# A change to a kernel

A Trainium2 kernel in Tile. Each change is traced through the code before it is run; then its result is given, and at the end why.

## The inputs

From the reference program:

~~~python
D_MODEL = 1024
BATCH = 1
SEQ = 256
DEPTH = 1
HG_HEADS = 4
HG_KDIM = 128
HG_VDIM = 128
HG_KWIDTH = HG_HEADS * HG_KDIM
HG_WIDTH = HG_HEADS * HG_VDIM
DA_HEADS = 4
DA_HEAD_DIM = 64
DA_WIDTH = DA_HEADS * 2 * DA_HEAD_DIM
MIX_WIDTH = HG_WIDTH + DA_WIDTH
IN_SIZES = (HG_KWIDTH, HG_KWIDTH, HG_WIDTH, HG_WIDTH, DA_WIDTH, DA_WIDTH, DA_WIDTH)
IN_WIDTH = sum(IN_SIZES)
D_FF = -(-8 * D_MODEL // (3 * 256)) * 256
CHUNK = 64
Q_BLOCK = 128
EPS = 1e-6
N_MOD = 6
GLA_HEADS = 4
GLA_DK = 128
GLA_DV = 256
GLA_QK = GLA_HEADS * GLA_DK
GLA_V = GLA_HEADS * GLA_DV
GLA_GATE_RANK = 16
GLA_GATE_TEMP = 16.0
RET_HEADS = 4
RET_DK = 256
RET_DV = 512
RET_QK = RET_HEADS * RET_DK
RET_V = RET_HEADS * RET_DV
ROPE_BASE = 10000.0
IN_SPLITS = (GLA_QK, GLA_QK, GLA_V, GLA_V, GLA_GATE_RANK, RET_QK, RET_QK, RET_V, RET_V, D_MODEL, D_MODEL)
D_IN = sum(IN_SPLITS)
N_GROUPS = 4
EXPERTS_PER_GROUP = 8
N_EXPERTS = N_GROUPS * EXPERTS_PER_GROUP
TOP_K_IN_GROUP = 2
EXPERT_HIDDEN = 512
def setup_inputs(seed=0):
    out = dict(first_inputs(seed))
    for name, value in second_inputs(seed + 1).items():
        if name != "x":
            out[name + "_2"] = value
    return out
def setup_inputs(seed=0):
    import zlib
    import numpy as np
    out = dict(_drawn_inputs(seed))
    spreads = {}
    factors = {'hgrn_gnorm_w': 3.169,
     'diff_lambda_k1': 5.668,
     'diff_lambda_q2': 5.68,
     'diff_subln_w': 7.13,
     'norm2_w': 5.772,
     'gla_norm_w_2': 11.398,
     'ret_norm_w_2': 11.847,
     'router_group_b_2': 9.086,
     'norm_ffn_w_2': 3.438,
     'router_expert_b_2': 8.0}
    for name, (base, spread) in spreads.items():
        noise = np.random.default_rng([zlib.crc32(name.encode()), seed]).standard_normal(out[name].shape)
        drawn = base * np.exp(spread * noise) if base else spread * noise
        out[name] = __import__('jax').numpy.asarray(drawn.astype(out[name].dtype))
    for name, factor in factors.items():
        out[name] = (out[name] * factor).astype(out[name].dtype)
    return out
~~~

## The kernel

This version passes the check below. Parts that the changes do not touch are left out, as marked.

~~~python
from contextlib import ExitStack
import concourse.bass as bass
import concourse.tile as tile
from concourse import mybir
from concourse._compat import with_exitstack
F32 = mybir.dt.float32
F32R = mybir.dt.float32r
I32 = mybir.dt.int32
AF = mybir.ActivationFunctionType
ALU = mybir.AluOpType
AX = mybir.AxisListType
PSUM = bass.MemoryType.PSUM
EPS = 1e-6
D = 1024
T = 256
DFF = 2816
LEVELS = (32, 16, 8, 4, 2, 1, 0)
NE = 32
# ... lines 19 to 24 stand in the diff
C_IOTA = C_TRI + 128
C_REV = C_IOTA + 64
C_THETA = C_REV + 36
C_RES = C_THETA + 4
C_DIST = C_RES
C_DECAY = C_DIST + 512
C_N = C_DECAY + 1024
def _constants():
    import numpy as np
    c = np.zeros((128, C_N), np.float32)
    i = np.arange(128)
    c[:, C_ID:C_ID + 128] = np.eye(128)
    s, t = i[:, None], i[None, :]
    for n, m in enumerate(LEVELS):
        if m:
            k = (s // (2 * m) == t // (2 * m)) & (s % (2 * m) < m)
            c[:, C_MASK + 64 * n:C_MASK + 64 * (n + 1)] = k[:, i % (2 * m) >= m]
        else:
            c[:, C_MASK + 64 * n:C_MASK + 64 * n + 128] = s == t
    for b in range(2):
        q, k = i[:, None] + 128 * b, np.arange(256)[None, :]
        c[:, C_DIST + 256 * b:C_DIST + 256 * (b + 1)] = np.where(k <= q, (k - q).astype(np.float32), -1e30)
    for h in range(4):
        lg = np.log(1.0 - 2.0 ** (-5.0 - h))
        rel = np.arange(256)[None, :] - i[:, None]
        c[:, C_DECAY + 256 * h:C_DECAY + 256 * (h + 1)] = np.where(rel >= 0, np.exp(lg * np.maximum(rel, 0)) / 16.0, 0.0)
    c[:, C_TRI:C_TRI + 128] = s < t
    c[:, C_IOTA:C_IOTA + 64] = np.arange(64)
    c[:, C_REV:C_REV + 4] = 4 - np.arange(4)
    c[:, C_REV + 4:C_REV + 36] = 32 - np.arange(32)
    f = np.float32
    c[:, C_THETA] = f(1.0) / (f(10000.0) ** np.linspace(0.0, 1.0, 128, dtype=f))
# ... lines 57 to 63 stand in the diff
class Net:
    def __init__(self, ctx, tc, t, out, cap=64, dbg=None):
        self.tc, self.nc, self.t, self.out, self.cap = tc, tc.nc, t, out, cap
        self.dbg = dbg or {}
        ent = ctx.enter_context
        self.const = ent(tc.tile_pool(name="const", bufs=1))
        self.small = ent(tc.tile_pool(name="small", bufs=1))
        self.ps = ent(tc.tile_pool(name="ps", bufs=8, space=PSUM))
        self.st = ent(tc.tile_pool(name="st", bufs=NST))
# ... lines 73 to 75 left out
    def psum(self):
        return self.ps.tile([128, 512], F32, name="acc")[:, :]
    def w4(self, dt=F32, n=1024):
        return self.p4.tile([128, n], dt, name="w4", tag="w4")[:, :]
    def w2(self, dt=F32, n=512):
        return self.p2.tile([128, n], dt, name="w2", tag="w2")[:, :]
    def sm(self, n=4):
        assert n <= 16
        t = self.small.tile([128, 16], F32, name="sm", tag="sm", bufs=24)
        return t[:, :n]
# ... lines 86 to 90 left out
    def split_w(self, src, shape):
        nc = self.nc
        n = shape[0] * shape[1] * (shape[2] if len(shape) > 2 else 1)
        h = self.ph.tile([128, 2048], F32R, name="wh", tag="wh")
        l = self.ph.tile([128, 2048], F32R, name="wl", tag="wl")
# ... lines 96 to 99 left out
        hv, lv = h[:, :n].rearrange(pat, **kw), l[:, :n].rearrange(pat, **kw)
# ... lines 101 to 115 left out
        for _ in range(n):
# ... lines 117 to 121 left out
    def drain(self, g=None):
        while self.bg if g is None else g in self.bg:
            self.pump()
    def unit_b(self, st, x, c0, nk, outs, first, last, rot=False):
        nc = self.nc
        if rot:
            h, l = self.split_w(st.rearrange("p c (e two) -> p c two e", two=2), (nk, 2, 128))
        else:
            h, l = self.split_w(st, (nk, 256))
        for f, o in enumerate(outs):
            for c in range(nk):
                ws = slice(c * 256 + f * 128, c * 256 + (f + 1) * 128)
                nc.tensor.matmul(o, h[:, ws], x.h[c0 + c], start=first and c == 0, stop=False)
                nc.tensor.matmul(o, h[:, ws], x.l[c0 + c], start=False, stop=False)
                nc.tensor.matmul(o, l[:, ws], x.h[c0 + c], start=False, stop=last and c == nk - 1)
    def load_b(self, w, col):
        return self.load(w[:, col:col + 256].rearrange("(c p) n -> p c n", p=128), 8, 256)
    def proj_b(self, w, col, ncol, x, cb, rot=False, rate=1):
        for u in range(ncol // 256):
            st = self.load_b(w, col + 256 * u)
            p = self.psum()
# ... lines 143 to 168 stand in the diff
            for j in range(2):
                c = c0 + j
                for t in ts:
                    xh, xl = x.h[c][:, t * 128:(t + 1) * 128], x.l[c][:, t * 128:(t + 1) * 128]
                    s = [slice(j * 1024 + q * 512, j * 1024 + (q + 1) * 512) for q in range(2)]
                    for q in qs:
                        nc.tensor.matmul(p[t][q], xh, h[:, s[q]], start=c == 0, stop=False)
                        nc.tensor.matmul(p[t][q], xh, l[:, s[q]], start=False, stop=False)
                    for q in qs:
                        nc.tensor.matmul(p[t][q], xl, h[:, s[q]], start=False, stop=c == nk - 1)
        held = []
        for g in range(0, nk, 2):
            st = self.load(w[g * 128:(g + 2) * 128, :].rearrange("(c p) n -> p c n", p=128), 2, 1024)
            h, l = self.split_w(st, (2, 1024))
            if g + 4 >= nk:
                held.append((g, h, l))
# ... lines 185 to 190 stand in the diff
                    block(c0, h, l, (t,), (q,))
                cb(t, q, p[t][q])
    def rstd(self, ss, n, w):
        nc = self.nc
        v, r = self.sm(w), self.sm(w)
        nc.vector.tensor_scalar(v, ss, 1.0 / n, EPS, op0=ALU.mult, op1=ALU.add)
        nc.gpsimd.tensor_tensor(r, v, self.neghalf[:, :w], op=ALU.pow)
        return r
    def square_sum(self, h, junk):
        ss = self.sm(2)
        for q in range(2):
            s = slice(q * 512, (q + 1) * 512)
            self.nc.scalar.activation(junk[:, s], h[:, s], AF.Square, accum_out=ss[:, q:q + 1])
        return ss
    def mean_eps(self, ss, mul=None):
        nc = self.nc
        v = self.sm(1)
# ... lines 208 to 210 left out
        nc.vector.tensor_scalar(v, v, 1.0 / D, EPS, op0=ALU.mult, op1=ALU.add)
# ... lines 212 to 236 left out
    def norm_cols(self, ps, scale, shift=None, x=None, c0=0, c1=8):
        nc = self.nc
        x = x or self.new_xt(8)
        for c in range(c0, c1, 2):
            p = ps[c // 2]
            u = self.w2() if shift is not None else None
            for i in range(2):
                k = c + i
                pi = p[:, i * 256:(i + 1) * 256]
                if shift is None:
                    nc.scalar.activation(x.h[k], pi, AF.Copy, scale=scale(k))
                    nc.vector.scalar_tensor_tensor(x.l[k], pi, scale(k), x.h[k].bitcast(F32), op0=ALU.mult, op1=ALU.subtract)
                else:
                    ui = u[:, i * 256:(i + 1) * 256]
                    nc.scalar.activation(x.h[k], pi, AF.Identity, scale=scale(k), bias=shift(k))
                    nc.vector.tensor_scalar(ui, pi, scale(k), shift(k), op0=ALU.mult, op1=ALU.add)
                    nc.vector.tensor_sub(x.l[k], ui, x.h[k].bitcast(F32))
        return x
    def bcast_row(self, ap, n, dt=F32):
        return bass.AP(tensor=ap.tensor, offset=ap.offset, ap=[[0, 128], [1, n]])
    def setup(self):
# ... lines 258 to 287 stand in the diff
        self.neghalf = self.const.tile([128, 16], F32, name="neghalf")
        nc.vector.memset(self.neghalf, -0.5)
# ... lines 290 to 304 stand in the diff
        nc.scalar.activation(s, self.c("c", 0, 8), AF.Silu)
        self.spad = self.const.tile([128, 8, 32], F32, name="spad")
        nc.vector.memset(self.spad, 0.0)
        nc.vector.tensor_copy(self.spad[:, :, 0:1], s[:, :, None])
        self.modc = self.const.tile([128, 4, 8], F32, name="modc")
        self.a1 = self.const.tile([128, 8], F32, name="a1")
        self.modn = {}
    def gate_tile(self, part):
        g = self.w4()
        a = self.t["b_ada"]
        self.nc.sync.dma_start(g, bass.AP(tensor=a.tensor, offset=a.offset + part * 1024, ap=[[0, 128], [1, 1024]]))
        self.modn[part] = g
    def ada01(self, half):
        nc, t = self.nc, self.t
        ms = []
        for part in (1, 0):
            c0 = part * 1024 + half * 512
            p = self.psum()
            for k in range(2):
                st = self.load(t["w_ada"][0, k * 512:(k + 1) * 512, c0:c0 + 512].rearrange("(c p) n -> p c n", p=128), 4, 512)
                for j in range(4):
                    nc.tensor.matmul(p[32 * j:32 * (j + 1), :], self.spad[:, 4 * k + j, :], st[:, j, :],
                                     start=k == 0, stop=k == 1, tile_position=(0, 32 * j))
            m = self.w2()
            nc.scalar.activation(m, p, AF.Copy)
            ms.append((part, m))
        yield
        q = self.psum()
# ... lines 333 to 338 stand in the diff
                nc.vector.scalar_tensor_tensor(self.a1[:, s], self.modc[:, 1, s], 1.0, self.c("norm1_w", half * 4, 4), op0=ALU.add, op1=ALU.mult)
        yield
    def ada(self, part):
        nc, t = self.nc, self.t
        col = {0: 0, 1: 1, 3: 2, 4: 3}
        if part in (2, 5):
            self.gate_tile(part)
        late = None
        for half in range(2):
            c0 = part * 1024 + half * 512
            hs = slice(half * 512, (half + 1) * 512)
            p = self.psum()
            for k in range(2):
                st = self.load(t["w_ada"][0, k * 512:(k + 1) * 512, c0:c0 + 512].rearrange("(c p) n -> p c n", p=128), 4, 512)
                for j in range(4):
                    nc.tensor.matmul(p[32 * j:32 * (j + 1), :], self.spad[:, 4 * k + j, :], st[:, j, :],
                                     start=k == 0, stop=k == 1, tile_position=(0, 32 * j))
            m = self.w2()
            nc.scalar.activation(m, p, AF.Copy)
            yield
            def finish(m=m, hs=hs, half=half):
                q = self.psum()
                if part in (2, 5):
                    g = self.modn[part]
                    nc.tensor.matmul(q, self.ones, m, start=True, stop=True)
                    nc.vector.tensor_add(g[:, hs], g[:, hs], q)
                else:
# ... lines 366 to 372 stand in the diff
        late()
    def decay_scores(self, q, k, b, es, out):
        nc = self.nc
        f = lambda a, n: a.rearrange("p (b i) -> p b i", i=n)
        at = [self.w2() for _ in range(2)]
        out += at
        for a in at:
            nc.gpsimd.memset(a, 0.0)
        gk, gq = self.w4(), self.w4()
        b64 = f(b, 64)
        nc.vector.tensor_sub(f(gk, 64), b64, b64[:, :, 63:64].to_broadcast([128, 16, 64]))
        nc.scalar.activation(gk, gk, AF.Exp, scale=-es)
        nc.scalar.activation(gq, b, AF.Exp, scale=es)
        eb = self.sm(16)
        nc.scalar.activation(eb, b64[:, :, 63], AF.Exp, scale=es)
        nc.vector.tensor_mul(gk, gk, k)
        yield
        nc.vector.tensor_mul(gq, gq, q)
        sx = self.w2()
        g3 = lambda a, h, c: a[:, h * 256 + c * 64:h * 256 + (c + 1) * 64]
        for h in range(4):
            nc.vector.tensor_scalar(sx[:, h * 64:(h + 1) * 64], g3(gk, h, 0), eb[:, h * 4 + 1:h * 4 + 2], None, op0=ALU.mult)
# ... lines 395 to 426 left out
        for n, m in enumerate(LEVELS):
            nxt = factors(LEVELS[n + 1]) if n + 1 < len(LEVELS) else None
# ... lines 429 to 431 left out
            for i in range(2):
                if p is None or not m:
                    p = self.psum()
                for h in range(4):
                    o = i * 256 + h * 64 if m else h * 128
                    for half in range(2):
# ... lines 438 to 444 left out
                        nc.tensor.matmul(p[half * 64:(half + 1) * 64, o:o + w], left, right, start=True, stop=True,
                                         tile_position=(0, 64 * half))
# ... lines 447 to 466 left out
    def gated(self, ps, nh, gate):
        nc = self.nc
        per = nh // len(ps)
        dv = 512 // per
        ss = self.sm(nh)
        for b, p in enumerate(ps):
            sq = self.w2()
            nc.scalar.activation(sq, p, AF.Square)
            nc.vector.tensor_reduce(ss[:, b * per:(b + 1) * per], sq.rearrange("p (h v) -> p h v", h=per), axis=AX.X, op=ALU.add)
        r = self.rstd(ss, dv, nh)
        ys = []
        for b, p in enumerate(ps):
            y = self.w2()
            if gate is None:
                nc.vector.tensor_mul(y.rearrange("p (h v) -> p h v", h=per), p.rearrange("p (h v) -> p h v", h=per),
                                     r[:, b * per:(b + 1) * per, None].to_broadcast([128, per, dv]))
            else:
                for h in range(per):
                    s = slice(h * dv, (h + 1) * dv)
                    nc.vector.scalar_tensor_tensor(y[:, s], p[:, s], r[:, b * per + h:b * per + h + 1], gate(b)[:, s],
                                                   op0=ALU.mult, op1=ALU.mult)
            ys.append(y)
        return ys
    def to_xt(self, y, w, dst, c0, i):
        nc = self.nc
        n = w.shape[1]
        p = self.psum()
        for j in range(4):
            nc.tensor.transpose(p[:, j * 128:(j + 1) * 128], y[:, j * 128:(j + 1) * 128], self.ident)
        v = lambda a: a.rearrange("p (c t) -> p c t", c=4)
        hi, lo = [v(a)[:, :, i * 128:(i + 1) * 128] for a in (dst.h4[c0 // 4], dst.l4[c0 // 4])]
        if n <= 2:
            for j in range(n):
                e = slice(j, 4, n)
                nc.scalar.activation(hi[:, e, :], v(p)[:, e, :], AF.Copy, scale=w[:, j:j + 1])
                nc.vector.scalar_tensor_tensor(lo[:, e, :], v(p)[:, e, :], w[:, j:j + 1], hi[:, e, :].bitcast(F32),
                                               op0=ALU.mult, op1=ALU.subtract)
        else:
# ... lines 505 to 513 stand in the diff
            x.l4.append(l)
            for j in range(4):
                x.add(h[:, j * 256:(j + 1) * 256], l[:, j * 256:(j + 1) * 256])
        return x
# ... lines 518 to 536 stand in the diff
        def on_f(i, p):
            s = slice(i * 512, (i + 1) * 512)
            nc.scalar.activation(f[:, s], p, AF.Sigmoid)
            for j in range(2):
                hd = 2 * i + j
                s = slice(hd * 256, (hd + 1) * 256)
                nc.vector.tensor_scalar(f[:, s], f[:, s], olb[:, hd:hd + 1], lb[:, hd:hd + 1], op0=ALU.mult, op1=ALU.add)
# ... lines 544 to 563 stand in the diff
        for half in range(2):
            for _ in cols:
                break
# ... lines 567 to 580 stand in the diff
                    if not n:
                        nc.scalar.activation(f, f, AF.Ln)
                        b = self.cumsum(f)
# ... lines 584 to 597 stand in the diff
                for hd in range(4):
                    self.apply_scores(res[:2], res[2], i, hd, o[:, hd * 128:(hd + 1) * 128],
                                      lambda tt, hd=hd: v[:, tt * 512 + hd * 128:tt * 512 + (hd + 1) * 128])
                os.append(o)
# ... lines 602 to 614 stand in the diff
        nc.vector.tensor_reduce(lm[:, 0:2], lv[:, 0:2, :], axis=AX.X, op=ALU.add)
        nc.scalar.activation(lm[:, 2:4], lm[:, 0:2], AF.Exp)
        nc.vector.tensor_sub(lm[:, 4:5], lm[:, 3:4], lm[:, 2:3])
        nc.vector.tensor_scalar(lm[:, 5:6], lm[:, 4:5], 0.2, None, op0=ALU.subtract)
        nlam = self.const.tile([128, 1], F32, name="nlam")
        p = self.psum()
        nc.tensor.matmul(p[:, 0:1], self.ones[0:1, :], lm[:, 5:6], start=True, stop=True)
        nc.vector.tensor_copy(nlam, p[:, 0:1])
# ... lines 623 to 687 stand in the diff
                y = self.w2()
# ... lines 689 to 695 stand in the diff
        nc.vector.scalar_tensor_tensor(a2, self.modc[:, 3, :], 1.0, self.c("norm2_w", 0, 8), op0=ALU.add, op1=ALU.mult)
        g2 = self.ada(5)
        next(g2)
        tr = self.norm_tr(self.norm_rows(h))
        u = self.norm_cols(tr, lambda k_: a2[:, k_:k_ + 1], lambda k_: self.modc[:, 2, k_:k_ + 1])
        self.bg.append(g2)
        ff = XT()
        for g0 in range(0, DFF, 256):
            n = 256
            sg = []
            def on_g(i, p):
                s = self.w2()
                nc.scalar.activation(s, p, AF.Silu)
                sg.append(s)
            def on_u(i, p):
                s = sg[i]
                nc.vector.tensor_mul(s, s, p)
                x = self.w4(F32R)
                self.split_x(x[:, :512], x[:, 512:], s)
                for j in range(2):
                    ff.add(x[:, j * 256:(j + 1) * 256], x[:, 512 + j * 256:512 + (j + 1) * 256])
            self.proj_b(t["w_ffn_gate"][0], g0, n, u, on_g)
# ... lines 718 to 726 left out
        for i in range(2):
# ... lines 728 to 735 left out
            r2 = self.inv_sqrt(self.mean_eps(s2, rr))
# ... lines 737 to 771 left out
    def second(self):
# ... lines 773 to 783 left out
        wh, wl = self.split_w(st, (8, 128))
# ... lines 785 to 793 left out
        for i in range(2):
            p = self.psum()
            z, e = self.w2(), self.w2()
            for j in range(2):
                hd = 2 * i + j
# ... lines 799 to 809 left out
        res, ot = [], []
        def gla():
# ... lines 812 to 816 left out
            for i in range(2):
                os = [self.psum(), self.psum()]
                for hd in range(4):
                    self.apply_scores(res[:2], res[2], i, hd, os[hd // 2][:, (hd % 2) * 256:(hd % 2 + 1) * 256],
                                      lambda tt, hd=hd: v[tt][:, hd * 256:(hd + 1) * 256])
                ys = self.gated(os, 4, lambda b_, i=i: gg[i][:, b_ * 512:(b_ + 1) * 512])
# ... lines 823 to 836 left out
        for base in (3088, 4112):
            tiles = [self.w4(), self.w4()]
# ... lines 839 to 857 left out
        self.drain()
        self.proj_b(t["w_branch_gla_2"][0], 0, 1024, ot[0], mul_ma)
        rv, rg, rt = [], [], self.new_xt4(16)
# ... lines 861 to 872 left out
        def retention():
            a = scores(0)
            yield
            for hd in range(4):
                while len(rg) <= hd:
                    yield
                ys = []
# ... lines 880 to 900 left out
        for hd in range(4):
# ... lines 902 to 910 left out
        self.drain()
# ... lines 912 to 928 left out
    def route(self):
        nc, t = self.nc, self.t
        h = self.h
        const, mo = self.const, self.mo
# ... lines 933 to 982 left out
        V.tensor_tensor(ge, gl, gm.to_broadcast([128, 2, 4]), op=ALU.subtract)
        nc.scalar.activation(ge, ge, AF.Exp)
        V.tensor_reduce(gs, ge, axis=AX.X, op=ALU.add)
# ... lines 986 to 999 left out
        e, w1, w2 = tl(1), tl(1), tl(1)
# ... lines 1001 to 1038 left out
        for half in range(2):
# ... lines 1040 to 1047 left out
    def experts(self):
# ... lines 1049 to 1054 left out
        NR = 4
        for rd in range(NE // NR):
            e0 = rd * NR
# ... lines 1058 to 1074 left out
            for pr in range(NR // 2):
# ... lines 1076 to 1078 left out
                for wname, o in (("expert_w_gate_2", gp), ("expert_w_up_2", up)):
                    ws = [self.load_e(t[wname], e, 8) for e in es]
# ... lines 1081 to 1089 left out
                h4 = hid.rearrange("s (p c) -> s c p", c=4)
# ... lines 1091 to 1094 left out
                ws = [self.load_e(t["expert_w_down_2"], e, 4) for e in es]
# ... lines 1096 to 1117 left out
    def overflow(self):
# ... lines 1119 to 1121 left out
        with tc.If(n > self.cap):
            with tc.tile_pool(name="ov", bufs=1) as ov:
# ... lines 1124 to 1132 left out
                with tc.For_i(0, NE, 1) as e:
# ... lines 1134 to 1145 left out
                    for f in range(4):
                        pg, pu = self.psum(), self.psum()
                        for p, name in ((pg, "expert_w_gate_2"), (pu, "expert_w_up_2")):
                            for c in range(8):
                                w4 = w[name][c // 4].rearrange("p (c m f) -> p c f m", c=4, f=4)
# ... lines 1151 to 1161 left out
    def finish(self):
# ... lines 1163 to 1165 left out
        for i in range(2):
            o = self.tmp.tile([128, 1024], F32, name="fo", tag="t4", bufs=3)
            r = self.row_rstd(self.h[i], o)
            nc.vector.scalar_tensor_tensor(o, self.h[i], r, fw, op0=ALU.mult, op1=ALU.mult)
            (nc.sync, nc.scalar)[i].dma_start(self.out[0, i * 128:(i + 1) * 128, :], o)
    def run(self):
        tc, nc, t = self.tc, self.nc, self.t
        self.h = [self.const.tile([128, 1024], F32, name=f"h{i}") for i in range(2)]
        with tc.tile_pool(name="ph", bufs=3, reuse_waits="tile") as ph, \
                tc.tile_pool(name="p4", bufs=16, reuse_waits="tile") as p4, \
                tc.tile_pool(name="p2", bufs=9, reuse_waits="tile") as p2:
            self.ph, self.p4, self.p2 = ph, p4, p2
            self.bg = []
            self.setup()
            self.ada_setup()
            cols = self.ada01(0)
            next(cols)
            ps = self.norm_tr(self.norm_rows(self.h))
            tr = [self.w2() for _ in ps]
            for i, p in enumerate(ps):
# ... lines 1186 to 1192 stand in the diff
                tc.tile_pool(name="mo", bufs=1, reuse_waits="tile") as mo, \
                tc.tile_pool(name="tmp", bufs=2, reuse_waits="tile") as tmp:
            self.st2, self.mo, self.tmp = st2, mo, tmp
            self.route()
            self.experts()
            self.overflow()
            self.finish()
_INS = ["x", "c", "w_ada", "b_ada", "norm1_w", "w_in", "hgrn_lb_logits", "hgrn_gnorm_w", "diff_lambda_q1",
        "diff_lambda_k1", "diff_lambda_q2", "diff_lambda_k2", "diff_subln_w", "w_out", "norm2_w", "w_ffn_gate",
        "w_ffn_up", "w_ffn_down", "final_norm_w", "positions_2", "norm_mix_w_2", "w_in_2", "gla_gk_up_2",
        "gla_gk_bias_2", "gla_norm_w_2", "w_branch_gla_2", "ret_norm_w_2", "w_branch_ret_2", "w_out_2",
# ... lines 1204 to 1206 left out
def kernel_body(ctx: ExitStack, tc: tile.TileContext, t: dict, out: bass.AP, **kw):
# ... lines 1208 to 1225 left out
~~~

## The check

Each version is built for the chip and then run in the instruction-level simulator with its race detector on. The run must end, and the outputs must be finite and agree with the reference within bounds. A version can fail by a data race, a semaphore race, a deadlock, NaN or inf, wrong values, a read of memory that it has not written, or a refusal by the build. The simulator fills memory that was never written with NaN and refuses most reads of bytes that still belong to an earlier tile. Tile gives a tile its slot at its first write; tiles of one tag take their slots in the order in which the code first writes them, while other ready work may be reordered; a deadlock over slots is found when the kernel is built.

## Change 1, to the kernel above

~~~diff
--- before.py
+++ after.py
@@ -19,6 +19,7 @@
 HID = 512
 NST = 7
 NST2 = 8
+R0, R1, R2, R3, R4 = 2, 2, 2, 2, 2
 C_ID = 0
 C_MASK = 128
 C_TRI = C_MASK + 64 * 6 + 128
@@ -57,7 +58,7 @@
     return c
 class XT:
     def __init__(self):
-        self.h, self.l = [], []
+        self.h, self.l, self.h4, self.l4 = [], [], [], []
     def add(self, h, l):
         self.h.append(h)
         self.l.append(l)
@@ -143,26 +144,29 @@
             self.unit_b(st, x, 0, 8, (p[:, :256], p[:, 256:]), True, True, rot)
             cb(u, p)
             self.pump(rate)
+    def cols_a(self, p, h, l, x, c0):
+        nc = self.nc
+        for j in range(4):
+            c = c0 + j
+            hs, ls = h[:, j * 512:(j + 1) * 512], l[:, j * 512:(j + 1) * 512]
+            for t in range(2):
+                xh, xl = x.h[c][:, t * 128:(t + 1) * 128], x.l[c][:, t * 128:(t + 1) * 128]
+                nc.tensor.matmul(p[t], xh, hs, start=c == 0, stop=False)
+                nc.tensor.matmul(p[t], xh, ls, start=False, stop=False)
+                nc.tensor.matmul(p[t], xl, hs, start=False, stop=c == 7)
     def proj_a(self, w, col, x, cb, rate=1):
         nc = self.nc
         p = [self.psum(), self.psum()]
         for u in range(2):
             st = self.load(w[u * 512:(u + 1) * 512, col:col + 512].rearrange("(c p) n -> p c n", p=128), 4, 512)
             h, l = self.split_w(st, (4, 512))
-            for j in range(4):
-                c = u * 4 + j
-                hs, ls = h[:, j * 512:(j + 1) * 512], l[:, j * 512:(j + 1) * 512]
-                for t in range(2):
-                    xh, xl = x.h[c][:, t * 128:(t + 1) * 128], x.l[c][:, t * 128:(t + 1) * 128]
-                    nc.tensor.matmul(p[t], xh, hs, start=c == 0, stop=False)
-                    nc.tensor.matmul(p[t], xh, ls, start=False, stop=False)
-                    nc.tensor.matmul(p[t], xl, hs, start=False, stop=c == 7)
+            self.cols_a(p, h, l, x, u * 4)
             if not u:
                 self.pump(rate)
         for t in range(2):
             cb(t, p[t])
         self.pump(rate)
-    def rows_a(self, w, nk, x, cb, rate=0):
+    def rows_a(self, w, nk, x, cb, rate=0, before=None):
         nc = self.nc
         p = [[self.psum() for _ in range(2)] for _ in range(2)]
         def block(c0, h, l, ts, qs):
@@ -185,6 +189,7 @@
             else:
                 block(g, h, l, (0, 1), (0, 1))
                 self.pump(rate)
+        before and before()
         for t in range(2):
             for q in range(2):
                 for c0, h, l in held:
@@ -258,30 +263,11 @@
         nc, t = self.nc, self.t
         cst = self.const.tile([128, C_RES], F32, name="cst")
         self.cst = cst
+        self.cols, self.col = self.const.tile([128, 96], F32, name="cols"), {}
         nc.scalar.dma_start(cst[:, :128], t["cst"][:, :128])
-        groups = [[("c", 0, 8), ("norm1_w", 0, 8), ("b_ada", 0, 16)],
-                  [("b_ada", 3072, 16), ("norm2_w", 0, 8), ("hgrn_lb_logits", 0, 8), ("hgrn_gnorm_w", 0, 1),
-                   ("diff_subln_w", 0, 1), ("norm_mix_w_2", 0, 8), ("gla_gk_bias_2", 0, 4), ("gla_norm_w_2", 0, 2),
-                   ("ret_norm_w_2", 0, 16)]]
-        self.col, tiles, n = {}, [], 0
-        for gi, rows in enumerate(groups):
-            rt, r0 = self.w2()[:, :128], 0
-            for name, o, r in rows:
-                a = t[name]
-                nc.scalar.dma_start(rt[r0:r0 + r, :], bass.AP(tensor=a.tensor, offset=a.offset + o, ap=[[128, r], [1, 128]]))
-                self.col.setdefault(name, n + r0 if name != "b_ada" or not gi else None)
-                r0 += r
-            if gi:
-                self.col["b_ada2"] = n
-            tiles.append((rt, n, r0))
-            n += r0
-            if not gi:
-                for i in range(2):
-                    nc.scalar.dma_start(self.h[i], t["x"][0, i * 128:(i + 1) * 128, :])
-        self.lv = self.const.tile([1, 4, 64], F32, name="lv")
-        for i, m in enumerate(("diff_lambda_q1", "diff_lambda_q2", "diff_lambda_k1", "diff_lambda_k2")):
-            nc.scalar.dma_start(self.lv[:, i, :], t[m])
-        nc.scalar.dma_start(cst[:, 128:], t["cst"][:, 128:C_RES])
+        early = self.load_rows(nc.scalar, [("c", 0, 8), ("norm1_w", 0, 8), ("b_ada", 0, 16)])
+        for i in range(2):
+            nc.scalar.dma_start(self.h[i], t["x"][0, i * 128:(i + 1) * 128, :])
         self.ident = cst[:, C_ID:C_ID + 128]
         self.ones = self.const.tile([128, 128], F32, name="ones")
         nc.vector.memset(self.ones, 1.0)
@@ -290,15 +276,35 @@
         self.scanm = self.const.tile([128, 1024], F32, name="scanm")
         nc.gpsimd.memset(self.scanm, 1.0)
         nc.gpsimd.memset(self.scanm.rearrange("p (b i) -> p b i", i=64)[:, :, 0:1], 0.0)
-        self.cols = self.const.tile([128, n], F32, name="cols")
-        def columns(rt, o, r):
-            p = self.psum()
-            nc.tensor.transpose(p[:, :r], rt[:r, :], self.ident[:r, :r])
-            nc.vector.tensor_copy(self.cols[:, o:o + r], p[:, :r])
-        columns(*tiles[0])
-        self.late_columns = lambda: columns(*tiles[1])
+        self.columns(early)
+    def load_rows(self, eng, rows):
+        rt, r0, c0 = self.w2()[:, :128], 0, sum(r for r, _ in self.col.values())
+        for name, o, r in rows:
+            a = self.t[name]
+            eng.dma_start(rt[r0:r0 + r, :], bass.AP(tensor=a.tensor, offset=a.offset + o, ap=[[128, r], [1, 128]]))
+            self.col[name + str(o) if o else name] = (r, c0 + r0)
+            r0 += r
+        return rt, c0, r0
+    def columns(self, rows):
+        nc = self.nc
+        rt, c0, r = rows
+        p = self.psum()
+        nc.tensor.transpose(p[:, :r], rt[:r, :], self.ident[:r, :r])
+        nc.vector.tensor_copy(self.cols[:, c0:c0 + r], p[:, :r])
+    def late_setup(self):
+        nc, t = self.nc, self.t
+        rows = self.load_rows(nc.sync, [
+            ("b_ada", 3072, 16), ("norm2_w", 0, 8), ("hgrn_lb_logits", 0, 8), ("hgrn_gnorm_w", 0, 1),
+            ("diff_subln_w", 0, 1), ("norm_mix_w_2", 0, 8), ("gla_gk_bias_2", 0, 4), ("gla_norm_w_2", 0, 2),
+            ("ret_norm_w_2", 0, 16)])
+        self.lv = self.const.tile([1, 4, 64], F32, name="lv")
+        for i, m in enumerate(("diff_lambda_q1", "diff_lambda_q2", "diff_lambda_k1", "diff_lambda_k2")):
+            nc.sync.dma_start(self.lv[:, i, :], t[m])
+        nc.sync.dma_start(self.cst[:, 128:], t["cst"][:, 128:C_RES])
+        return rows
     def c(self, name, i=0, n=1):
-        return self.cols[:, self.col[name] + i:self.col[name] + i + n]
+        c0 = self.col[name][1] + i
+        return self.cols[:, c0:c0 + n]
     def ada_setup(self):
         nc = self.nc
         s = self.sm(8)
@@ -333,6 +339,7 @@
         for part, m in ms:
             for i in range(4):
                 nc.tensor.matmul(q[:, part * 4 + i:part * 4 + i + 1], m[:, i * 128:(i + 1) * 128], self.ones[:, 0:1], start=True, stop=True)
+        for part, m in ms:
             s = slice(half * 4, (half + 1) * 4)
             nc.vector.tensor_add(self.modc[:, part, s], q[:, part * 4:part * 4 + 4], self.c("b_ada", part * 8 + half * 4, 4))
             if part:
@@ -366,7 +373,7 @@
                     for i in range(4):
                         nc.tensor.matmul(q[:, i:i + 1], m[:, i * 128:(i + 1) * 128], self.ones[:, 0:1], start=True, stop=True)
                     nc.vector.tensor_add(self.modc[:, col[part], half * 4:(half + 1) * 4], q[:, :4],
-                                         self.c("b_ada2", (col[part] - 2) * 8 + half * 4, 4))
+                                         self.c("b_ada3072", (col[part] - 2) * 8 + half * 4, 4))
             if late:
                 late()
             late = finish
@@ -505,9 +512,8 @@
             u = v(self.w2())
             nc.vector.tensor_mul(u, v(p), w[:, :, None].to_broadcast([128, 4, 128]))
             self.split_x(hi, lo, u)
-    def new_xt4(self, nch):
-        x = XT()
-        x.h4, x.l4 = [], []
+    def new_xt4(self, nch, x=None):
+        x = x or XT()
         for i in range(0, nch, 4):
             h, l = self.w4(F32R), self.w4(F32R)
             x.h4.append(h)
@@ -518,19 +524,20 @@
     def first(self):
         nc, t = self.nc, self.t
         tc = self.tc
-        l0, l1 = self.c("hgrn_lb_logits", 0, 4), self.c("hgrn_lb_logits", 4, 4)
-        mx, e0, e1 = self.sm(4), self.sm(4), self.sm(4)
         lb = self.const.tile([128, 4], F32, name="lb")
         olb = self.const.tile([128, 4], F32, name="olb")
-        nc.vector.tensor_max(mx, l0, l1)
-        nc.vector.tensor_sub(e0, l0, mx)
-        nc.vector.tensor_sub(e1, l1, mx)
-        nc.scalar.activation(e0, e0, AF.Exp)
-        nc.scalar.activation(e1, e1, AF.Exp)
-        nc.vector.tensor_add(e1, e1, e0)
-        nc.vector.reciprocal(e1, e1)
-        nc.vector.tensor_mul(lb, e0, e1)
-        nc.vector.tensor_scalar(olb, lb, -1.0, 1.0, op0=ALU.mult, op1=ALU.add)
+        def lower_bounds():
+            l0, l1 = self.c("hgrn_lb_logits", 0, 4), self.c("hgrn_lb_logits", 4, 4)
+            mx, e0, e1 = self.sm(4), self.sm(4), self.sm(4)
+            nc.vector.tensor_max(mx, l0, l1)
+            nc.vector.tensor_sub(e0, l0, mx)
+            nc.vector.tensor_sub(e1, l1, mx)
+            nc.scalar.activation(e0, e0, AF.Exp)
+            nc.scalar.activation(e1, e1, AF.Exp)
+            nc.vector.tensor_add(e1, e1, e0)
+            nc.vector.reciprocal(e1, e1)
+            nc.vector.tensor_mul(lb, e0, e1)
+            nc.vector.tensor_scalar(olb, lb, -1.0, 1.0, op0=ALU.mult, op1=ALU.add)
         h = self.h
         w = t["w_in"][0]
         q, k, f = self.w4(), self.w4(), self.w4()
@@ -544,20 +551,15 @@
             s = slice(i * 512, (i + 1) * 512)
             nc.vector.tensor_scalar(k[:, s], f[:, s], -1.0, 1.0, op0=ALU.mult, op1=ALU.add)
         def keep(dst, scale=1.0):
-            def cb(i, p):
-                if scale == 1.0:
-                    nc.vector.tensor_copy(dst[:, i * 512:(i + 1) * 512], p)
-                else:
-                    nc.vector.tensor_scalar(dst[:, i * 512:(i + 1) * 512], p, scale, None, op0=ALU.mult)
-            return cb
-        aq, ak, av = self.w4(), self.w4(), self.w4()
+            return lambda i, p: nc.scalar.activation(dst[:, i * 512:(i + 1) * 512], p, AF.Copy, scale=scale)
+        v, g = self.w4(), self.w4()
         u = self.new_xt(8)
-        cbs = ((512, on_f), (0, keep(q)), (2048, keep(aq, 0.125)))
+        cbs = ((512, on_f), (0, keep(q)), (1024, keep(v)))
         acc = [[self.psum(), self.psum()] for _ in cbs]
         tr, cols = self.tr
         zero = self.w2(F32R)
         nc.vector.memset(zero.bitcast(F32), 0.0)
-        for p in acc:
+        for p in acc[:2]:
             for i in range(2):
                 nc.tensor.matmul(p[i], zero[:, :128], zero, start=True, stop=False)
         del p
@@ -567,14 +569,19 @@
             self.norm_cols(tr, lambda k_: self.a1[:, k_:k_ + 1], lambda k_: self.modc[:, 0, k_:k_ + 1], u, 4 * half, 4 * half + 4)
             for n, (col, cb) in enumerate(cbs):
                 st = self.load(w[half * 512:(half + 1) * 512, col:col + 512].rearrange("(c p) n -> p c n", p=128), 4, 512)
+                if n == 1 and not half:
+                    rows = self.late_setup()
                 wh, wl = self.split_w(st, (4, 512))
-                for f_ in range(4):
-                    o = acc[n][f_ // 2][:, (f_ % 2) * 256:(f_ % 2 + 1) * 256]
-                    for c in range(4):
-                        ws, kc = slice(c * 512 + f_ * 128, c * 512 + (f_ + 1) * 128), half * 4 + c
-                        nc.tensor.matmul(o, wh[:, ws], u.h[kc], start=False, stop=False)
-                        nc.tensor.matmul(o, wh[:, ws], u.l[kc], start=False, stop=False)
-                        nc.tensor.matmul(o, wl[:, ws], u.h[kc], start=False, stop=kc == 7 and f_ % 2 == 1)
+                if n == 2:
+                    self.cols_a(acc[n], wh, wl, u, 4 * half)
+                else:
+                    for f_ in range(4):
+                        o = acc[n][f_ // 2][:, (f_ % 2) * 256:(f_ % 2 + 1) * 256]
+                        for c in range(4):
+                            ws, kc = slice(c * 512 + f_ * 128, c * 512 + (f_ + 1) * 128), half * 4 + c
+                            nc.tensor.matmul(o, wh[:, ws], u.h[kc], start=False, stop=False)
+                            nc.tensor.matmul(o, wh[:, ws], u.l[kc], start=False, stop=False)
+                            nc.tensor.matmul(o, wl[:, ws], u.h[kc], start=False, stop=kc == 7 and f_ % 2 == 1)
                 if half:
                     for i in range(2):
                         cb(i, acc[n][i])
@@ -584,14 +591,13 @@
                 elif n == 1:
                     cols = self.ada01(1)
                     next(cols)
+                    self.columns(rows)
+                    lower_bounds()
         del acc
-        res = []
-        v, g, mix = self.w4(), self.w4(), []
+        res, mixt = [], XT()
         def hgrn():
             yield from self.decay_scores(q, k, b, 1.0, res)
-            while not mix:
-                yield
-            mx_ = mix[0]
+            self.new_xt4(4, mixt)
             os = []
             for i in range(2):
                 o = self.psum()
@@ -602,13 +608,16 @@
             ys = [self.gated([os[i]], 4, lambda b_, i=i: g[:, i * 512:(i + 1) * 512])[0] for i in range(2)]
             yield
             for i in range(2):
-                self.to_xt(ys[i], self.c("hgrn_gnorm_w"), mx_, 0, i)
-            yield
-        self.bg.append(hgrn())
+                self.to_xt(ys[i], self.c("hgrn_gnorm_w"), mixt, 0, i)
+        hg = hgrn()
+        self.bg.append(hg)
+        self.bg.append(self.ada(2))
+        self.proj_a(w, 1536, u, lambda i, p: nc.scalar.activation(g[:, i * 512:(i + 1) * 512], p, AF.Silu), rate=R0)
+        aq, ak, av = self.w4(), self.w4(), self.w4()
         dist_t = self.w2()
         nc.sync.dma_start(dist_t, t["cst"][:, C_DIST:C_DIST + 512])
-        self.bg.append(self.ada(2))
-        self.proj_b(w, 2560, 512, u, keep(ak), rate=2)
+        self.proj_b(w, 2048, 512, u, keep(aq, 0.125), rate=R1)
+        self.proj_b(w, 2560, 512, u, keep(ak), rate=R2)
         lv = self.lv
         lm = self.const.tile([1, 8], F32, name="lm")
         nc.vector.tensor_mul(lv[:, 0:2, :], lv[:, 0:2, :], lv[:, 2:4, :])
@@ -623,65 +632,73 @@
         sub = self.const.tile([128, 1], F32, name="sub")
         nc.vector.tensor_scalar(sub, self.c("diff_subln_w"), 0.8, None, op0=ALU.mult)
         wts = [self.w2(), self.w4()]
+        got_v = []
         def attention():
-            def weights(i, hd):
+            def weights(i, heads):
                 n = 128 * (i + 1)
-                slope = 2.0 ** (-2.0 * (hd + 1))
-                s = self.w2()
-                s3 = s.rearrange("p (m k) -> p m k", m=2)[:, :, :n]
-                for m in range(2):
+                s = self.w4()
+                s4 = s.rearrange("p (h m k) -> p h m k", m=2, k=n)
+                nh = len(heads)
+                for j0 in range(0, nh, 2 - i):
                     p = self.psum()
-                    r = slice(m * 64, (m + 1) * 64)
-                    nc.tensor.matmul(p[:, :n], aq[r, hd * 256 + i * 128:hd * 256 + (i + 1) * 128],
-                                     ak[r, hd * 256:hd * 256 + n], start=True, stop=True, tile_position=(64 * m, 0))
-                    nc.vector.scalar_tensor_tensor(s3[:, m, :], dist_t[:, 256 * i:256 * i + n], slope, p[:, :n],
+                    for j in range(j0, j0 + 2 - i):
+                        hd = heads[j]
+                        pj = p[:, (j - j0) * 256:(j - j0) * 256 + 2 * n]
+                        for m in range(2):
+                            r = slice(m * 64, (m + 1) * 64)
+                            nc.tensor.matmul(pj[:, m * n:(m + 1) * n], aq[r, hd * 256 + i * 128:hd * 256 + (i + 1) * 128],
+                                             ak[r, hd * 256:hd * 256 + n], start=True, stop=True, tile_position=(64 * m, 0))
+                        nc.vector.scalar_tensor_tensor(
+                            s4[:, j, :, :], dist_t[:, None, 256 * i:256 * i + n].to_broadcast([128, 2, n]), 2.0 ** (-2.0 * (hd + 1)),
+                            pj.rearrange("p (m k) -> p m k", m=2), op0=ALU.mult, op1=ALU.add)
+                mx, sm = self.sm(2 * nh), self.sm(2 * nh)
+                s3 = s.rearrange("p (g k) -> p g k", k=n)
+                nc.vector.tensor_reduce(mx, s3, axis=AX.X, op=ALU.max, negate=True)
+                for j in range(2 * nh):
+                    nc.scalar.activation(s3[:, j, :], s3[:, j, :], AF.Exp, bias=mx[:, j:j + 1], accum_out=sm[:, j:j + 1])
+                r = self.sm(2 * nh)
+                nc.vector.reciprocal(r, sm)
+                r2 = r.rearrange("p (h m) -> p h m", m=2)
+                nc.vector.tensor_scalar(r2[:, :, 1], r2[:, :, 1], nlam, None, op0=ALU.mult)
+                for j in range(nh):
+                    nc.scalar.activation(s4[:, j, 1, :], s4[:, j, 1, :], AF.Copy, scale=r[:, 2 * j + 1:2 * j + 2])
+                    nc.vector.scalar_tensor_tensor(s4[:, j, 0, :], s4[:, j, 0, :], r[:, 2 * j:2 * j + 1], s4[:, j, 1, :],
                                                    op0=ALU.mult, op1=ALU.add)
-                mx, sm = self.sm(2), self.sm(2)
-                nc.vector.tensor_reduce(mx, s3, axis=AX.X, op=ALU.max, negate=True)
-                for m in range(2):
-                    nc.scalar.activation(s3[:, m, :], s3[:, m, :], AF.Exp, bias=mx[:, m:m + 1], accum_out=sm[:, m:m + 1])
-                r = self.sm(2)
-                nc.vector.reciprocal(r, sm)
-                nc.vector.tensor_mul(r[:, 1:2], r[:, 1:2], nlam)
-                nc.scalar.activation(s3[:, 1, :], s3[:, 1, :], AF.Copy, scale=r[:, 1:2])
-                nc.vector.scalar_tensor_tensor(s3[:, 0, :], s3[:, 0, :], r[:, 0:1], s3[:, 1, :], op0=ALU.mult, op1=ALU.add)
-                return s
-            todo = [(i, hd) for i in range(2) for hd in range(4)]
+                return s4
+            todo = [(0, (0, 1, 2, 3)), (1, (0, 1)), (1, (2, 3))]
             s = weights(*todo[0])
             yield
-            for j, (i, hd) in enumerate(todo):
-                nxt = weights(*todo[j + 1]) if j < 7 else None
-                n = 128 * (i + 1)
+            for n, (i, heads) in enumerate(todo):
+                nxt = weights(*todo[n + 1]) if n < 2 else None
                 pt = self.psum()
-                for kt in range(i + 1):
-                    nc.tensor.transpose(pt[:, kt * 128:(kt + 1) * 128], s[:, kt * 128:(kt + 1) * 128], self.ident)
-                nc.scalar.activation(wts[i][:, hd * n:hd * n + n], pt[:, :n], AF.Copy)
+                for j in range(4):
+                    hj, kt = j // (i + 1), j % (i + 1)
+                    nc.tensor.transpose(pt[:, j * 128:(j + 1) * 128], s[:, hj, 0, kt * 128:(kt + 1) * 128], self.ident)
+                o = wts[i][:, (n - 1) * 512:n * 512] if i else wts[0]
+                nc.scalar.activation(o, pt, AF.Copy)
                 s = nxt
                 yield
+            while not got_v:
+                yield
+            self.new_xt4(4, mixt)
+            ays = []
+            for i in range(2):
+                o = self.psum()
+                for hd in range(4):
+                    for kt in range(i + 1):
+                        nc.tensor.matmul(o[:, hd * 128:(hd + 1) * 128], wts[i][:, (hd * (i + 1) + kt) * 128:(hd * (i + 1) + kt + 1) * 128],
+                                         av[:, kt * 512 + hd * 128:kt * 512 + (hd + 1) * 128], start=kt == 0, stop=kt == i)
+                ays.append(self.gated([o], 4, None)[0])
+            yield
+            for i in range(2):
+                self.to_xt(ays[i], sub, mixt, 4, i)
         att = attention()
         self.bg.append(att)
-        self.proj_a(w, 1024, u, lambda i, p: nc.scalar.activation(v[:, i * 512:(i + 1) * 512], p, AF.Copy), rate=2)
+        self.proj_a(w, 3072, u, keep(av), rate=R3)
+        got_v.append(1)
+        self.drain(hg)
         self.bg.append(self.ada(3))
-        self.proj_a(w, 1536, u, lambda i, p: nc.scalar.activation(g[:, i * 512:(i + 1) * 512], p, AF.Silu), rate=3)
         self.bg.append(self.ada(4))
-        mix.append(self.new_xt4(8))
-        mixt = mix[0]
-        self.proj_a(w, 3072, u, lambda i, p: nc.scalar.activation(av[:, i * 512:(i + 1) * 512], p, AF.Copy), rate=4)
-        self.drain()
-        os = []
-        for i in range(2):
-            o = self.psum()
-            for hd in range(4):
-                for kt in range(i + 1):
-                    nc.tensor.matmul(o[:, hd * 128:(hd + 1) * 128], wts[i][:, (hd * (i + 1) + kt) * 128:(hd * (i + 1) + kt + 1) * 128],
-                                     av[:, kt * 512 + hd * 128:kt * 512 + (hd + 1) * 128], start=kt == 0, stop=kt == i)
-            os.append(o)
-        ays = [self.gated([o], 4, None)[0] for o in os]
-        def att_t():
-            for i in range(2):
-                self.to_xt(ays[i], sub, mixt, 4, i)
-            yield
-        self.bg.append(att_t())
         def add_gated(part):
             def cb(i, q_, p):
                 s = slice(q_ * 512, (q_ + 1) * 512)
@@ -689,7 +706,7 @@
                 nc.vector.tensor_mul(y, p, self.modn[part][:, s])
                 nc.vector.tensor_add(h[i][:, s], h[i][:, s], y)
             return cb
-        self.rows_a(t["w_out"][0], 8, mixt, add_gated(2), rate=1)
+        self.rows_a(t["w_out"][0], 8, mixt, add_gated(2), rate=R4, before=lambda: self.drain(att))
         self.drain()
         self.dump("h1", h[0])
         a2 = self.const.tile([128, 8], F32, name="a2")
@@ -1186,7 +1203,6 @@
                 (nc.vector.tensor_copy if i % 2 else nc.scalar.copy)(tr[i], p)
             del ps
             self.tr = tr, cols
-            self.late_columns()
             self.first()
             self.second()
         with tc.tile_pool(name="st2", bufs=NST2, reuse_waits="tile") as st2, \
~~~

### Trace

1. Hunks in order.
 - `R0..R4 = 2`: pump rates.
 - `XT`: `h4`, `l4` now always exist.
 - `cols_a` holds the body of `proj_a`; `rows_a` gains `before`.
 - Setup: one early row load; `cols` fixed at 96 columns; the second row load, `lv` and `cst[:, 128:]` move to `late_setup` on the sync queue.
 - `c()` reads `self.col[name][1]`.
 - `ada01`: the matmuls into bank `q` all precede its reads.
 - `ada`: key `b_ada3072`.
 - `new_xt4` can extend an existing XT.
 - `lower_bounds` is delayed.
 - `first`: `acc[2]` accumulates v instead of aq; `late_setup` and `columns(rows)` run in half 0.
 - hgrn allocates its own four chunks of `mixt`.
 - Attention scores move from a w2 per head to a w4 per head group, and from one PSUM tile per map m to a shared tile; AV moves into the generator.
 - `rows_a` drains `att` before its held blocks.

2. Does `cols` fit and do names resolve? Early rows: 8+8+16 = 32. Late rows: 16+8+8+1+1+8+4+2+16 = 64. The sum is 96, the tile's width. `c0` in `load_rows` is the sum of earlier counts, so 0, then 32. `name + str(o) if o else name` gives `b_ada3072`, which `ada` reads at offsets 0 to 12, four at a time, within 16. `ada01` reads `b_ada` at 0 to 12, within 16. This closes.

3. Is anything late read too early? `late_setup` runs at half 0, n == 1. `columns(rows)` and `lower_bounds()` stand in `elif n == 1:`, whose indentation pairs it with `if half:`, so they run in half 0. `on_f`, which reads `lb` and `olb`, runs in half 1, n == 0. `decay_scores`, the user of the masks' region, comes after that. `lv` is first read after the second `proj_b`. `ident` needs only `cst[:, :128]`, which the early DMA fills. Closed by `if n == 1 and not half: rows = self.late_setup()`.

4. Does v accumulate without the zero matmul? `for p in acc[:2]` leaves out `acc[2]`. `cols_a(acc[2], wh, wl, u, 0)` issues `start=c == 0` at j = 0 for each t, over a whole 512-column bank; the other 11 matmuls per t in that half have start False. The second call uses c = 4..7, with the last xl matmul stopping at c = 7. Each t has its own PSUM tile, so no second start clears its bits. By contrast, the zeroed pairs hold two 256-column groups in each bank and still get the zero start. The result has rows of tokens, as `proj_a` gave v before. Closed.

5. Are `mixt` indices sound? `to_xt` takes `dst.h4[c0 // 4]`: hgrn writes index 0, attention index 1. Either generator's `new_xt4(4, mixt)` appends one entry, so attention needs hgrn's call to have happened before its own `to_xt`. Attention yields once for weights, three times in the loop, then waits on `got_v`. Before `got_v`, 12 pumps run without `att` and 4 with it. The pump body is left out, so its rotation cannot be confirmed. In a front-only pump hgrn leads; in a rotating pump hgrn has also a large lead. No failure follows from printed lines. In `rows_a`, g = 0 and 2 use chunks 0..3, finished by `drain(hg)`; g = 4 and 6 are held, and `before and before()` precedes their use.

6. Space in w4 (16 slots), around the av projection: u about 4 (`new_xt` unprinted), v, g, modn, aq, ak, av, two s tiles, `wts[1]`, and hgrn's two mixt tiles give 15. u dies before attention allocates its pair. w2 loses the two per-head s tiles. Temporaries of decay are partly unprinted; no shortage follows.

7. Shapes of `weights`. i = 0: n = 128, `s` of 1024 splits into 4 heads × 2 × 128; j0 = 0, 2; `pj` spans columns 0..255 and 256..511. i = 1: n = 256, 2 heads × 2 × 256; j0 = 0, 1; `pj` spans 0..511. `scalar_tensor_tensor` reads one SBUF and one PSUM tensor, legal on VectorE. `2 * nh` is at most 8, within `sm`. Transposes read `s[:, hj, 0, ...]`: for i = 1, j = 0..3 gives hj 0,0,1,1 and kt 0,1,0,1, matching the `wts` indexing. The values are arranged correctly.

8. Which PSUM do the two maps write? The new line is `nc.tensor.matmul(pj[:, m * n:(m + 1) * n], aq[r, ...], ak[r, ...], start=True, stop=True, tile_position=(64 * m, 0))`, with `r = slice(m * 64, (m + 1) * 64)`. For m = 0 the operands are partitions 0..63, row tile 0; for m = 1 they are 64..127, row tile 64. In the first trip, head 0 writes columns 0..127 from row tile 0 and 128..255 from row tile 64; head 1 does the same at 256..511. All four outputs cover 128 partitions of one `self.psum()` tile, which is one 2 KiB bank.

9. Do the starts harm data? Each matmul is a complete one-step group, and a start clears bits, not data, so accumulation is not the problem.

10. Is there order between m = 0 and m = 1? Both are on TensorE, no instruction stands between them, and their bytes are disjoint. The Trainium skill's PSUM page states that different row tiles may not access one PSUM bank at the same time, that software must synchronise them, and that doing so raises a collision at four or more fp32 columns. Its tensor-engine page states that matmuls on distinct row groups run concurrently, about 4 ns apart. Tile keeps only queue order between two TensorE instructions, which is not enough across row tiles.

11. Do columns or quadrants separate them? Both outputs cover all four quadrants of one bank, and disjoint columns do not help. In the removed lines, `p = self.psum()` stood inside `for m in range(2)`, one bank per row tile. The other printed `tile_position` uses, `(0, 32 * j)` and `(0, 64 * half)`, are column tiles on disjoint partitions, which may share a bank. The conflict is new and recurs in each `weights` call.

12. Weighing. Setup, v accumulation, indexing and shapes close; pump rotation and slot room rest partly on unprinted lines with no failure shown. The fault met first is the shared bank of step 10, present in every score block with nothing ordering the two row tiles. The forecast is a PSUM bank conflict between the m = 0 and m = 1 score matmuls; the main doubt is whether the check's detector models row-tile overlap.

Verdict before the run: it fails with a data race (chance of passing: 22 in 100).

### Result

The version failed with a data race.

~~~text
PsumBankConflict: PSUM bank conflict (core 0): PE WRITE(acc_1212) and the earlier PE WRITE(acc_1212) both use PSUM bank 5, partitions 0-31, and nothing orders them: the earlier instruction is PE instruction #730 and engine PE is only synchronized with PE instructions through #672. PSUM collision: two Tensor Engine matmuls from different row tiles (stationary operands at SBUF partitions 0 and 64, tiling mode 64x128) write the same PSUM bank quadrant (partitions 0-127 and 0-127) without ordering. The PE array runs different row tiles of one tiling mode concurrently; on trn2 this is NRT error 1004 (PSUM_COLLISION) at 4 or more fp32 columns per matmul and silently wrong sums at 1-2 columns.
Prior Instruction I-1213 :  PE Matmult wait:S[DVE_49]>=111 out=[dt.float32@acc_1212_set:[[512, 128], [1, 128]]] in=[dt.float32@w4_730_set:[[1024, 64], [1, 128]], dt.float32@w4_729_set:[[1024, 64], [1, 128]]] start_tensor_calc=True stop_tensor_calc=True tile_size=(64, 128) tile_position=(0, 0) 
Current Instruction I-1214 :  PE Matmult out=[dt.float32@acc_1212_set+128:[[512, 128], [1, 128]]] in=[dt.float32@w4_730_set+65536:[[1024, 64], [1, 128]], dt.float32@w4_729_set+65536:[[1024, 64], [1, 128]]] start_tensor_calc=True stop_tensor_calc=True tile_size=(64, 128) tile_position=(64, 0)  update:S[PE_49]+=2
~~~

## Trying a fix

Step 10 found this fault: in `acc_1212`, I-1213 at `tile_position=(0, 0)` writes columns 0 to 127, and I-1214 at (64, 0) starts at column 128 of the same bank 5. Each map `m` needs its own `self.psum()` tile; one holds every head of a group.

~~~diff
--- before.py
+++ after.py
@@ -640,16 +640,13 @@
                 s4 = s.rearrange("p (h m k) -> p h m k", m=2, k=n)
                 nh = len(heads)
-                for j0 in range(0, nh, 2 - i):
+                for m in range(2):
                     p = self.psum()
-                    for j in range(j0, j0 + 2 - i):
-                        hd = heads[j]
-                        pj = p[:, (j - j0) * 256:(j - j0) * 256 + 2 * n]
-                        for m in range(2):
-                            r = slice(m * 64, (m + 1) * 64)
-                            nc.tensor.matmul(pj[:, m * n:(m + 1) * n], aq[r, hd * 256 + i * 128:hd * 256 + (i + 1) * 128],
-                                             ak[r, hd * 256:hd * 256 + n], start=True, stop=True, tile_position=(64 * m, 0))
-                        nc.vector.scalar_tensor_tensor(
-                            s4[:, j, :, :], dist_t[:, None, 256 * i:256 * i + n].to_broadcast([128, 2, n]), 2.0 ** (-2.0 * (hd + 1)),
-                            pj.rearrange("p (m k) -> p m k", m=2), op0=ALU.mult, op1=ALU.add)
+                    r = slice(m * 64, (m + 1) * 64)
+                    for j, hd in enumerate(heads):
+                        nc.tensor.matmul(p[:, j * n:(j + 1) * n], aq[r, hd * 256 + i * 128:hd * 256 + (i + 1) * 128],
+                                         ak[r, hd * 256:hd * 256 + n], start=True, stop=True, tile_position=(64 * m, 0))
+                    for j, hd in enumerate(heads):
+                        nc.vector.scalar_tensor_tensor(s4[:, j, m, :], dist_t[:, 256 * i:256 * i + n], 2.0 ** (-2.0 * (hd + 1)),
+                                                       p[:, j * n:(j + 1) * n], op0=ALU.mult, op1=ALU.add)
                 mx, sm = self.sm(2 * nh), self.sm(2 * nh)
                 s3 = s.rearrange("p (g k) -> p g k", k=n)
~~~

Each bank now receives one row tile only. Four heads of 128 columns or two of 256 fill 512 columns exactly, and each `weights` call still takes two PSUM tiles. Every start belongs to a complete one-step group, so cleared bits lose nothing. The `s4` layout is unchanged. The remaining risk is a second fault hidden behind this one, chiefly in the unprinted pump order or in the AV stage; that keeps the chance short of certain. Chance of passing: 80 in 100.

The patched version passed the check.

The run confirms the cure: each map has its own bank, and queue order suffices within one row tile; the patched version was not run on a chip. No extra order is forced on the two maps. Given up is the joint broadcast `scalar_tensor_tensor` over both maps: the three `weights` calls now add the distances with 16 `scalar_tensor_tensor` instead of 8. The shared w4 score tile and grouped heads stay.

## Why change 1 failed

The deciding rule comes from the Trainium skill's PSUM page: different row tiles may not use one bank × quadrant at the same time, and software has to keep them apart. Before change 1, the separate `self.psum()` call for each `m` protected these lines.

A chip would meet this fault too: the page measured error 1004 at four or more fp32 columns, and here there are 128 or 256. This kernel itself was not run on one.

The trace in hindsight. The forecast was right, and for the reported cause. Steps 8, 10 and 11 decided it, and they hold; the pair reported is the head 0 pair that step 8 wrote out.

Step 5 rested on the left-out pump body, and step 6 on the unprinted `new_xt` and decay temporaries. The failing version was built and reached the simulator, so neither a missing `h4` entry nor a deadlock over slots was present in it. The run also settles step 12's doubt: the detector models row tiles. The patched version passed the whole check, so the check found no second fault behind the first.

To carry over. When a change packs several matmuls into one PSUM tile, compare their row tile positions: outputs from different row tiles of one tiling mode into the same bank × quadrant need a real wait, an explicit drain or separate banks, even with disjoint columns.
